# Rework of the tail of the mixture-of-experts phase: the last expert's down-projection, its scatter into the residual, and the final stores

A Trainium2 kernel in Tile, reviewed for correctness before it was run.

## The reference

~~~python
import math
import jax
import jax.numpy as jnp
from jax import lax
import numpy as np
D_MODEL = 1024
BATCH = 1
SEQ = 256
DEPTH = 2
N_MIXERS = 2
CONV_WIDTH = 3
N_HEADS = 8
HEAD_DIM = 64
V_DIM = 2 * HEAD_DIM
ROPE_THETA = 500000.0
ROT_DIM = HEAD_DIM // 4
Q_BLOCK = 128
D_FF = 2816
N_EXPERTS = 8
TOP_K = 2
D_FF_EXPERT = 3584
RMS_EPS = 1e-6
N_CONV_LAYERS = (DEPTH + 1) // 2
N_ATTN_LAYERS = DEPTH // 2
kernel_name = 'hybrid_shortconv_diffattn_moe_encoder'
def rmsnorm(x, g):
    xf = x.astype(jnp.float32)
    y = xf * lax.rsqrt(jnp.mean(xf * xf, axis=-1, keepdims=True) + RMS_EPS)
    return (y * g.astype(jnp.float32)).astype(x.dtype)
def swiglu(h, w1, w3, w2):
    return (jax.nn.silu(h @ w1) * (h @ w3)) @ w2
def short_conv_mixer(h, w_in, conv_w, w_out):
    S = h.shape[1]
    b_gate, c_gate, v = jnp.split(h @ w_in, 3, axis=-1)
    u = c_gate * v
    pad = CONV_WIDTH // 2
    up = jnp.pad(u, ((0, 0), (pad, pad), (0, 0)))
    conv = sum(up[:, j:j + S] * conv_w[j] for j in range(CONV_WIDTH))
    return (b_gate * conv) @ w_out
def rope_partial(t, cos, sin):
    half = ROT_DIM // 2
    t1 = t[..., :half]
    t2 = t[..., half:ROT_DIM]
    return jnp.concatenate([t1 * cos - t2 * sin, t2 * cos + t1 * sin, t[..., ROT_DIM:]], axis=-1)
def diff_attention(h, positions, w_in, q_norm, k_norm, lam_q1, lam_k1, lam_q2, lam_k2, subln, w_out, lambda_init):
    Bsz, S, _ = h.shape
    q, k, v = jnp.split(h @ w_in, 3, axis=-1)
    q = rmsnorm(q.reshape(Bsz, S, N_HEADS, 2, HEAD_DIM), q_norm)
    k = rmsnorm(k.reshape(Bsz, S, N_HEADS, 2, HEAD_DIM), k_norm)
    v = v.reshape(Bsz, S, N_HEADS, V_DIM)
    inv_freq = ROPE_THETA ** (-jnp.arange(0, ROT_DIM, 2, dtype=jnp.float32) / ROT_DIM)
    ang = positions.astype(jnp.float32)[..., None] * inv_freq
    cos = jnp.cos(ang)[:, :, None, None, :].astype(h.dtype)
    sin = jnp.sin(ang)[:, :, None, None, :].astype(h.dtype)
    q = rope_partial(q, cos, sin) * (HEAD_DIM ** -0.5)
    k = rope_partial(k, cos, sin)
    lam = (jnp.exp(jnp.sum(lam_q1.astype(jnp.float32) * lam_k1.astype(jnp.float32)))
           - jnp.exp(jnp.sum(lam_q2.astype(jnp.float32) * lam_k2.astype(jnp.float32)))
           + lambda_init)
    n_blk = S // Q_BLOCK
    qb = q.reshape(Bsz, n_blk, Q_BLOCK, N_HEADS, 2, HEAD_DIM).transpose(1, 0, 2, 3, 4, 5)
    def block(q_blk):
        s = jnp.einsum('bqhcd,bkhcd->bhcqk', q_blk, k).astype(jnp.float32)
        p = jax.nn.softmax(s, axis=-1)
        a = p[:, :, 0] - lam * p[:, :, 1]
        return jnp.einsum('bhqk,bkhe->bqhe', a.astype(v.dtype), v)
    o = lax.map(block, qb)
    o = o.transpose(1, 0, 2, 3, 4).reshape(Bsz, S, N_HEADS, V_DIM)
    o = rmsnorm(o, subln) * (1.0 - lambda_init)
    return o.reshape(Bsz, S, N_HEADS * V_DIM) @ w_out
def moe_swiglu(h, router, w1, w3, w2):
    Bsz, S, D = h.shape
    t = h.reshape(Bsz * S, D)
    logits = (t @ router).astype(jnp.float32)
    top_v, top_i = lax.top_k(logits, TOP_K)
    gates = jax.nn.softmax(top_v, axis=-1)
    combine = jnp.sum(jax.nn.one_hot(top_i, N_EXPERTS, dtype=jnp.float32) * gates[..., None], axis=1)
    out = jnp.zeros_like(t)
    for e in range(N_EXPERTS):
        out = out + combine[:, e:e + 1].astype(t.dtype) * swiglu(t, w1[e], w3[e], w2[e])
    return out.reshape(Bsz, S, D)
def setup_inputs(seed: int = 0) -> dict:
    key = jax.random.key(seed)
    ks = iter(jax.random.split(key, 32))
    D = D_MODEL
    QKV = 2 * N_HEADS * HEAD_DIM * 2 + N_HEADS * V_DIM
    def nrm(shape, scale):
        return jax.random.normal(next(ks), shape, jnp.float32) * scale
    def gain(shape):
        return 1.0 + 0.05 * jax.random.normal(next(ks), shape, jnp.float32)
    return {
        'x': jax.random.normal(next(ks), (BATCH, SEQ, D), jnp.float32),
        'positions': jnp.broadcast_to(jnp.arange(SEQ, dtype=jnp.int32), (BATCH, SEQ)),
        'norm_mix': gain((DEPTH, D)),
        'norm_ffn': gain((DEPTH, D)),
        'conv_in': nrm((N_CONV_LAYERS, D, 3 * D), D ** -0.5),
        'conv_w': nrm((N_CONV_LAYERS, CONV_WIDTH, D), CONV_WIDTH ** -0.5),
        'conv_out': nrm((N_CONV_LAYERS, D, D), D ** -0.5),
        'attn_in': nrm((N_ATTN_LAYERS, D, QKV), D ** -0.5),
        'q_norm': gain((N_ATTN_LAYERS, HEAD_DIM)),
        'k_norm': gain((N_ATTN_LAYERS, HEAD_DIM)),
        'lam_q1': nrm((N_ATTN_LAYERS, HEAD_DIM), 0.1),
        'lam_k1': nrm((N_ATTN_LAYERS, HEAD_DIM), 0.1),
        'lam_q2': nrm((N_ATTN_LAYERS, HEAD_DIM), 0.1),
        'lam_k2': nrm((N_ATTN_LAYERS, HEAD_DIM), 0.1),
        'subln': gain((N_ATTN_LAYERS, V_DIM)),
        'attn_out': nrm((N_ATTN_LAYERS, N_HEADS * V_DIM, D), (N_HEADS * V_DIM) ** -0.5),
        'ffn_w1': nrm((N_CONV_LAYERS, D, D_FF), D ** -0.5),
        'ffn_w3': nrm((N_CONV_LAYERS, D, D_FF), D ** -0.5),
        'ffn_w2': nrm((N_CONV_LAYERS, D_FF, D), D_FF ** -0.5),
        'router': nrm((N_ATTN_LAYERS, D, N_EXPERTS), D ** -0.5),
        'moe_w1': nrm((N_ATTN_LAYERS, N_EXPERTS, D, D_FF_EXPERT), D ** -0.5),
        'moe_w3': nrm((N_ATTN_LAYERS, N_EXPERTS, D, D_FF_EXPERT), D ** -0.5),
        'moe_w2': nrm((N_ATTN_LAYERS, N_EXPERTS, D_FF_EXPERT, D), D_FF_EXPERT ** -0.5),
    }
def reference(x, positions, norm_mix, norm_ffn, conv_in, conv_w, conv_out, attn_in, q_norm, k_norm,
              lam_q1, lam_k1, lam_q2, lam_k2, subln, attn_out, ffn_w1, ffn_w3, ffn_w2,
              router, moe_w1, moe_w3, moe_w2):
    for i in range(DEPTH):
        j = i // N_MIXERS
        h = rmsnorm(x, norm_mix[i])
        if i % N_MIXERS == 0:
            x = x + short_conv_mixer(h, conv_in[j], conv_w[j], conv_out[j])
        else:
            lambda_init = 0.8 - 0.6 * math.exp(-0.3 * i)
            x = x + diff_attention(h, positions, attn_in[j], q_norm[j], k_norm[j], lam_q1[j], lam_k1[j],
                                   lam_q2[j], lam_k2[j], subln[j], attn_out[j], lambda_init)
        h = rmsnorm(x, norm_ffn[i])
        f = i // 2
        if i % 2 == 0:
            x = x + swiglu(h, ffn_w1[f], ffn_w3[f], ffn_w2[f])
        else:
            x = x + moe_swiglu(h, router[f], moe_w1[f], moe_w3[f], moe_w2[f])
    return x
_drawn_inputs = setup_inputs
def setup_inputs(seed=0):
    import zlib
    import numpy as np
    out = dict(_drawn_inputs(seed))
    spreads = {}
    factors = {'lam_q1': 3.224, 'lam_k1': 8.0, 'lam_q2': 2.744, 'lam_k2': 5.128}
    for name, (base, spread) in spreads.items():
        noise = np.random.default_rng([zlib.crc32(name.encode()), seed]).standard_normal(out[name].shape)
        drawn = base * np.exp(spread * noise) if base else spread * noise
        out[name] = jnp.asarray(drawn.astype(out[name].dtype))
    for name, factor in factors.items():
        out[name] = (out[name] * factor).astype(out[name].dtype)
    return out
~~~

## The kernel before

This version passed the check below.

Parts that the change does not touch are left out, as marked.

~~~python
import math
from contextlib import ExitStack
import numpy as np
import concourse.bass as bass
import concourse.tile as tile
from concourse import mybir
from concourse.bass import ds
from concourse._compat import with_exitstack
F32 = mybir.dt.float32
F32R = mybir.dt.float32r
I32 = mybir.dt.int32
BF16 = mybir.dt.bfloat16
AF = mybir.ActivationFunctionType
OP = mybir.AluOpType
AX = mybir.AxisListType
ET = mybir.EngineType
PSUM = bass.MemoryType.PSUM
P = 128
D = 1024
KD = D // P
NT = 256
NB = NT // P
DFF = 2816
KF = DFF // P
NE = 8
DFE = 3584
KE = DFE // P
NH = 8
HD = 64
ROT = 16
THETA = 500000.0
EPS = 1e-6
LAMBDA_INIT = 0.8 - 0.6 * math.exp(-0.3 * 1)
UNIT = 2048
RAW = 7
SPL = 4
HIS = SPL + 1
GT = 15
GB = 3
HB = 1
NARROW = 64
ORDER = (0, 7, 1, 6, 2, 5, 3, 4)
WIDE = 4
# ... lines 44 to 58 left out
def kernel_body(ctx: ExitStack, tc: tile.TileContext, x_in, positions, norm_mix, norm_ffn, conv_in,
# ... lines 60 to 62 left out
    V, S, T = nc.vector, nc.scalar, nc.tensor
    const = ctx.enter_context(tc.tile_pool(name="const", bufs=1))
    small = ctx.enter_context(tc.tile_pool(name="small", bufs=2))
    rawp = ctx.enter_context(tc.tile_pool(name="raw", bufs=RAW))
    splp = ctx.enter_context(tc.tile_pool(name="spl", bufs=SPL))
    work = ctx.enter_context(tc.tile_pool(name="work", bufs=2))
    psum = ctx.enter_context(tc.tile_pool(name="psum", bufs=4, space=PSUM))
    def mm_bank(name="mm"):
        return psum.tile([P, 512], F32, name=name, tag="mm", bufs=4)
    def yd_bank(name="yd"):
        return psum.tile([P, 512], F32, name=name, tag="yd", bufs=2)
    def tp_bank(name="tp"):
        return psum.tile([P, 512], F32, name=name, tag="tp", bufs=2)
    def tok(b):
        return slice(b * P, (b + 1) * P)
    def bcast(ap, off, n):
        return bass.AP(tensor=ap.tensor, offset=ap.offset + off, ap=[[0, P], [1, n]])
# ... lines 80 to 82 left out
    class Stream:
        def __init__(self, units, whole=0):
            self.units = units
            self.whole = whole
            self.raw = {}
            self.high = {}
# ... lines 89 to 93 left out
        def dma_to(self, j):
            while self.nd <= min(j, len(self.units) - 1):
                src, nk, nf = self.units[self.nd]
                src = src()
                r = rawp.tile([P, UNIT], F32, name="raw", tag="raw")
                rv = r[:, :nk * nf].rearrange("p (k f) -> p k f", k=nk)
                parts = 2 if self.nd == len(self.units) - 1 else 1
                for i in range(parts):
                    k = slice(i * nk // parts, (i + 1) * nk // parts)
                    nc.sync.dma_start(rv[:, k], src[:, k])
                self.raw[self.nd] = r
                self.nd += 1
        def high_to(self, j):
            while self.nh <= min(j, len(self.units) - 1):
                i = self.nh
                self.dma_to(i)
                _, nk, nf = self.units[i]
                hi = splp.tile([P, UNIT], F32R, name="whi", tag="whi", bufs=HIS)
                for c in self.pieces(i):
                    S.activation(hi[:, c], self.raw[i][:, c], AF.Copy)
                self.high[i] = hi
                self.nh += 1
        def pieces(self, i):
            _, nk, nf = self.units[i]
            n = nk * nf
            step = n if i >= self.whole else n // 2
            return [slice(c, c + step) for c in range(0, n, step)]
        def split_to(self, j):
            while self.ns <= min(j, len(self.units) - 1):
                i = self.ns
                self.high_to(i)
                _, nk, nf = self.units[i]
                r, hi = self.raw.pop(i), self.high.pop(i)
                lo = splp.tile([P, UNIT], F32R, name="wlo", tag="wlo", bufs=SPL)
                for c in self.pieces(i):
# ... lines 129 to 131 left out
                self.dma_to(i + RAW)
        def get(self, i):
            self.split_to(i)
            return self.spl[i]
        def release(self):
            self.spl.pop(self.done)
            self.done += 1
            self.split_to(self.done - 1 + SPL)
            self.high_to(self.done - 1 + HIS)
    def cols(w, c0, cw, k0, nk):
        def src():
            a = w() if callable(w) else w
            return a[k0 * P:(k0 + nk) * P, c0:c0 + cw].rearrange("(k p) f -> p k f", p=P)
        return (src, nk, cw)
# ... lines 146 to 149 left out
    ai, ao = attn_in[0], attn_out[0]
    units = []
    for j in range(4):
        for part in (1, 2, 0):
            units.append(cols(ci, part * D + j * 256, 256, 0, KD))
    units += down_units(co, 0, KD)
    FCH = [(c0, min(512, DFF - c0)) for c0 in range(0, DFF, 512)]
    FPARTS = [(0, 3), (3, len(FCH))]
    for n0, n1 in FPARTS:
        for c0, cw in FCH[n0:n1]:
            nk = min(KD, UNIT // cw)
            for w in (f1, f3):
                for k0 in range(0, KD, nk):
                    units.append(cols(w, c0, cw, k0, nk))
        units += down_units(f2, 4 * n0, min(4 * n1, KF))
    for c0 in (0, 1024, 2048, 512, 1536, 2560):
        for k0 in (0, 4):
            units.append(cols(ai, c0, 512, k0, 4))
    units += down_units(ao, 0, KD)
    ECH = DFE // 512
    LAG = 2
    def stage_units(up, w2):
        us = []
        for n in range(ECH):
            for w in up:
                for k0 in (0, 4):
                    us.append(cols(w, n * 512, 512, k0, 4))
            if n >= LAG and w2 is not None:
                us += down_units(w2, 4 * (n - LAG), 4 * (n - LAG) + 4)
        return us + (down_units(w2, KE - 4 * LAG, KE) if w2 is not None else [])
    chosen = {}
    def expert_of(i):
# ... lines 182 to 184 left out
    def weights_of(w, i):
        return lambda: w[0, ds(expert_of(i), 1)].rearrange("o k f -> (o k) f")
    def expert_weights(i):
        if i == 0:
            return [w[0, 0] for w in (moe_w1, moe_w3, moe_w2)]
        return [weights_of(w, i) for w in (moe_w1, moe_w3, moe_w2)]
    n_static = len(units)
    w2 = None
    for i in range(NE):
        *up, w2_next = expert_weights(i)
        units += stage_units(up, w2)
        w2 = w2_next
    units += stage_units((), w2)
    st = Stream(units, n_static)
    x = const.tile([P, NB, D], F32)
    xf = x_in.rearrange("o (b p) d -> (o b) p d", p=P)
    outf = out.rearrange("o (b p) d -> (o b) p d", p=P)
    gains = {}
    def load_gain(key, ap, row, eng=nc.gpsimd):
        g = work.tile([P, D], F32, name="gain", tag="gain", bufs=1)
# ... lines 205 to 207 left out
    hp = phases.enter_context(tc.tile_pool(name="hp", bufs=1))
    ph1 = ctx.enter_context(ExitStack())
    p1 = ph1.enter_context(tc.tile_pool(name="p1", bufs=1))
    p1s = ph1.enter_context(tc.tile_pool(name="p1s", bufs=1))
    jp = p1.tile([P, P], I32)
    nc.gpsimd.iota(jp, pattern=[[1, P]], base=0, channel_multiplier=-1)
    ident = const.tile([P, P], F32)
    V.tensor_scalar(ident, jp, 0.0, None, op0=OP.is_equal)
    nc.sync.dma_start(x[:, 0, :], xf[0])
    nc.sync.dma_start(x[:, 1, :], xf[1])
    load_gain("conv", norm_mix, 0, nc.sync)
    st.dma_to(4)
    rows = p1.tile([24, P], F32)
    nc.sync.dma_start(rows, conv_w.rearrange("o l (k p) -> (o l k) p", p=P))
    posi = p1s.tile([P, NB], I32)
    nc.sync.dma_start(posi, positions.rearrange("o (b p) -> p (o b)", p=P))
    rows2 = p1.tile([3 + KD, P], F32)
    for c in range(2):
        nc.sync.dma_start(rows2[0:1, c * HD:(c + 1) * HD], q_norm)
        nc.sync.dma_start(rows2[1:2, c * HD:(c + 1) * HD], k_norm)
    nc.sync.dma_start(rows2[2:3, :], subln)
    nc.sync.dma_start(rows2[3:3 + KD, :], norm_ffn[1:2].rearrange("l (k p) -> (l k) p", p=P))
    grot = p1s.tile([P, 2, ROT], F32)
    lams = p1.tile([P, 4, HD], F32)
    nc.sync.dma_start(grot[:, 0, :], bcast(q_norm, 0, ROT))
    nc.sync.dma_start(grot[:, 1, :], bcast(k_norm, 0, ROT))
    for i, a in enumerate((lam_q1, lam_k1, lam_q2, lam_k2)):
        nc.sync.dma_start(lams[:, i, :], bcast(a, 0, HD))
    rsb = p1s.tile([P, KD, NE], F32)
    nc.sync.dma_start(rsb, router[0].rearrange("(k p) e -> p k e", p=P))
    st.dma_to(RAW - 1)
    warm = const.tile([P, 1], F32)
    V.memset(warm, 0.0)
    S.activation(warm, warm, AF.Silu)
    slot1 = const.tile([P, P], F32)
    nc.gpsimd.iota(slot1, pattern=[[1, P]], base=1, channel_multiplier=0, allow_small_or_imprecise_dtypes=True)
    jme = p1s.tile([P, NE, NE], F32)
    nc.gpsimd.iota(jme, pattern=[[-1, NE], [1, NE]], base=0, channel_multiplier=0,
                   allow_small_or_imprecise_dtypes=True)
    lower = const.tile([P, NE, NE], F32)
    tri = const.tile([P, P], BF16)
    ones = const.tile([P, P], BF16)
    def rsqrt(m, n, out=None):
        def t_(name, dt=F32):
            return small.tile([P, n], dt, name=name, tag=f"{name}{n}")
# ... lines 253 to 255 left out
        def times(out, a, c, y):
            if n == 1:
                V.scalar_tensor_tensor(out, a, c, y, op0=OP.mult if c is m else OP.add, op1=OP.mult)
            elif c is m:
                V.tensor_tensor(out, a, m, op=OP.mult)
                V.tensor_tensor(out, out, y, op=OP.mult)
            else:
                V.scalar_tensor_tensor(out, a, c, y, op0=OP.add, op1=OP.mult)
        r, p, q, y1 = t_("rt"), t_("rp"), t_("rq"), t_("rz")
        times(r, y, m, y)
        V.tensor_scalar(p, r, 0.375, -1.25, op0=OP.mult, op1=OP.add)
        V.tensor_tensor(q, p, r, op=OP.mult)
        times(y1, q, 1.875, y)
        r, p, y2 = t_("rt"), t_("rp"), t_("ry2") if out is None else out
        times(r, y1, m, y1)
        V.tensor_scalar(p, r, -0.5, 1.5, op0=OP.mult, op1=OP.add)
        V.tensor_tensor(y2, p, y1, op=OP.mult)
        return y2
    ys = {}
    def squares(b, i, y, ss):
        c = slice(i * 512, (i + 1) * 512)
        S.activation(y[:, c], x[:, b, c], AF.Square, scale=D ** -0.5, accum_out=ss[:, i:i + 1])
    def norm_begin():
        return work.tile([P, D], F32, name="y", tag="y"), small.tile([P, 2], F32, name="ss", tag="ss")
    def rstd_of(ss, out=None):
        m = small.tile([P, 1], F32, name="ms", tag="ms")
        V.tensor_scalar(m, ss[:, 0:1], ss[:, 1:2], EPS, op0=OP.add, op1=OP.add)
        return rsqrt(m, 1, out)
    def norm_pre(b, key):
# ... lines 285 to 288 left out
        for i in range(2):
            c = slice(i * 512, (i + 1) * 512)
            V.scalar_tensor_tensor(y[:, c], x[:, b, c], rstd, gains[key][:, c], op0=OP.mult, op1=OP.mult)
        ys[b] = y
    def transpose4(src, c0=0):
        tp = tp_bank()
        for c in range(4):
            T.transpose(tp[:, c * P:(c + 1) * P], src[:, (c0 + c) * P:(c0 + c + 1) * P], ident)
        return tp.rearrange("p (c t) -> p c t", c=4)
    def norm_T(b, hh, hl):
        for q in range(2):
            c = slice(4 * q, 4 * q + 4)
            split(hh[:, c, tok(b)], hl[:, c, tok(b)], transpose4(ys[b], 4 * q))
    def proj(outs, xt, w, tsl, first, last, c0=0, cw=None):
        hi, lo = w
        cw = cw or hi.shape[2] // len(outs)
        nk = hi.shape[1]
        for kk in range(nk):
            *xs, c = xt(kk)
            a = xs[0][:, c, tsl]
            passes = [(a, hi), (a, lo)] + [(x[:, c, tsl], hi) for x in xs[1:]]
            for j, (l, m) in enumerate(passes):
                for i, o in enumerate(outs):
                    T.matmul(o, lhsT=l, rhs=m[:, kk, c0 + i * cw:c0 + (i + 1) * cw], start=first and kk + j == 0,
                             stop=last and kk == nk - 1 and j == len(passes) - 1)
    def whole(xs, k0=0):
        return lambda k: (*xs, k0 + k)
    def chunked(tiles, k0):
        return lambda k: (*tiles[(k0 + k) // 4], (k0 + k) % 4)
    def order(n, lead_in, lead_out):
        lead_out = min(lead_out, n - lead_in)
        seq = []
        for i0, i1, step in ((0, lead_in, lead_in), (lead_in, n - lead_out, 1), (n - lead_out, n, lead_out)):
            for i in range(i0, i1, max(step, 1)):
                for b in range(NB):
                    seq += [(b, j) for j in range(i, i + step)]
        return seq
    def add_x(b, banks, halves=(0, 1)):
# ... lines 327 to 330 left out
    class Down:
        def __init__(self, u0, nu, xt):
            self.u0, self.nu, self.xt = u0, nu, xt
            self.banks = {}
        def step(self, b, i):
            if i == 0:
                f = yd_bank if b == 0 else mm_bank
# ... lines 338 to 341 left out
            if b == NB - 1:
                st.release()
        def last(self, b, n, then=lambda half: None, hold=False):
            for half in range(2):
                for i in range(self.nu - n, self.nu):
# ... lines 347 to 354 left out
    def hpair():
        return (hp.tile([P, KD, NT], F32R, name="hh", tag="hh"), hp.tile([P, KD, NT], F32R, name="hl", tag="hl"))
# ... lines 357 to 362 left out
    with ph1:
# ... lines 364 to 372 left out
        cw_col = const.tile([P, 24], F32)
        V.tensor_copy(cw_col, tpc[:, 0:24])
        def gtile():
            return (p1.tile([P, 4, NT], F32R, name="gh", tag="gh", bufs=GB),
                    p1.tile([P, 4, NT], F32R, name="gl", tag="gl", bufs=GB))
# ... lines 378 to 392 left out
        for j in range(4):
            pc = cproj(3 * j)
            csb = work.tile([P, 512], F32, name="csb", tag="w0")
# ... lines 396 to 398 left out
            u = work.tile([P, 2, NT], F32, name="u", tag="w1")
            V.tensor_tensor(u.rearrange("p m t -> p (m t)"), pv, csb, op=OP.mult)
            cv = work.tile([P, 2, NT], F32, name="cv", tag="w1")
# ... lines 402 to 408 left out
            z = work.tile([P, 2, NT], F32, name="z", tag="w0")
# ... lines 410 to 415 left out
        u0 = 12
        def finish(dn, seq, key, nxt, hh, hl):
            for n, (b, i) in enumerate(seq):
                if b < HB and i >= dn.nu - 3:
# ... lines 420 to 432 left out
        for part, (n0, n1) in enumerate(FPARTS):
# ... lines 434 to 438 left out
            def ffn_unit(b, i):
# ... lines 440 to 449 left out
                if which == 1:
                    s1b[b] = work.tile([P, 512], F32, name="s1", tag="w0")
                    S.activation(s1b[b][:, :cw], o, AF.Silu)
                    return
                g = work.tile([P, 512], F32, name="g", tag="w1")
# ... lines 455 to 482 left out
    with ExitStack() as ph:
        p2 = ph.enter_context(tc.tile_pool(name="p2", bufs=1))
        qT = p2.tile([P, NH, NT], F32, name="qT")
        kT = p2.tile([P, NH, NT], F32, name="kT", tag="kT")
# ... lines 487 to 489 left out
        def qk_unit(b, i):
# ... lines 491 to 499 left out
            if name == "v":
                if j == 0:
                    vt[b] = work.tile([P, D], F32, name="vt", tag="y")
                S.activation(vt[b][:, j * 512:(j + 1) * 512], bank, AF.Copy)
                return
            if (name, b) == ("q", 0):
                ssd[j] = small.tile([P, 32], F32, name="ss32", tag="ss32")
            t = p2.tile([P, 8, HD], F32, name="qkn", tag="t2k", bufs=6)
            S.activation(t.rearrange("p a d -> p (a d)"), bank, AF.Copy)
            sq = work.tile([P, 8, HD], F32, name="sq", tag="w0")
# ... lines 510 to 513 left out
        def qk_norm(j):
            m = small.tile([P, 32], F32, name="m32", tag="m32")
            V.tensor_scalar(m, ssd[j], EPS, None, op0=OP.add)
            rstd = rsqrt(m, 32)
            H = ROT // 2
            for b in range(NB):
                for nm, o, (c, s) in (("q", 16 * b, rope_q), ("k", 16 * b + 8, rope_k)):
                    t = qkn[b, nm, j]
                    V.tensor_tensor(t, t, rstd[:, o:o + 8].unsqueeze(2).to_broadcast([P, 8, HD]), op=OP.mult)
                    rr = work.tile([P, 2, 8, ROT], F32, name="rot", tag="w0")
# ... lines 524 to 538 left out
        def scores(i):
            b, h = steps[i]
            nmx = small.tile([P, 2], F32, name="nmx", tag="nmx")
            p = p2.tile([P, 2, NT], F32, name="p", tag="t2k", bufs=6)
            sm = small.tile([P, 2], F32, name="sm", tag="sm", bufs=4)
# ... lines 544 to 551 left out
        def weigh(i):
            p, sm = pr.pop(i)
            r = small.tile([P, 2], F32, name="r", tag="r", bufs=4)
            V.reciprocal(r, sm)
            w = small.tile([P, 1], F32, name="w", tag="w")
# ... lines 557 to 560 left out
        def weights_T(i):
# ... lines 562 to 565 left out
            aT = work.tile([P, NT], F32, name="aT", tag="w0")
            S.activation(aT, tp[:, :NT], AF.Copy)
            av[i] = (aT, r, tp)
        def attend(i):
# ... lines 570 to 576 left out
            if h % 4 == 0:
                osb[b, c] = work.tile([P, 4, P], F32, name="osb", tag="w1")
                oss[b, c] = small.tile([P, 4], F32, name="os", tag="os")
# ... lines 580 to 582 left out
            if h % 4 == 3:
                m = small.tile([P, 4], F32, name="m4", tag="m4")
# ... lines 585 to 587 left out
        def o_T(b, q):
# ... lines 589 to 591 left out
            V.scalar_tensor_tensor(ol[:, 4 * q:4 * q + 4, tok(b)], tv, gsub, o.bitcast(F32), op0=OP.mult,
                                   op1=OP.subtract)
        def step(i):
            weights_T(i)
            if i + 1 < 16:
# ... lines 597 to 641 left out
        rstdm = const.tile([P, NB], F32, name="rstdm")
        rstds = [rstdm[:, b:b + 1] for b in range(NB)]
        xt = p2.tile([P, NH, NT], F32, name="xt", tag="kT").rearrange("p h k -> p (h k)")
        logit = const.tile([P, NB, NE], F32, name="logit")
        sel1 = const.tile([P, NB, NE], F32, name="sel1")
        sel = const.tile([P, NB, NE], BF16, name="sel")
# ... lines 648 to 662 left out
        def rank_block(b):
# ... lines 664 to 666 left out
            gt = small.tile([P, NE, NE], F32, name="gt", tag="gt", bufs=2)
            eq = small.tile([P, NE, NE], F32, name="eq", tag="eq", bufs=2)
# ... lines 669 to 672 left out
            rank = small.tile([P, NE], F32, name="rank", tag="rank", bufs=2)
# ... lines 674 to 676 left out
        for q in range(2):
            route_half(0, q)
        def routing(half):
            route_half(1, half)
            if half == 0:
# ... lines 682 to 688 left out
    p3 = ctx.enter_context(tc.tile_pool(name="p3", bufs=1))
    p3s = ctx.enter_context(tc.tile_pool(name="p3s", bufs=1))
    slotn = p3.tile([P, P], F32)
    nc.gpsimd.iota(slotn, pattern=[[0, 2], [1, NARROW]], base=1, channel_multiplier=0,
                   allow_small_or_imprecise_dtypes=True)
    eids = p3s.tile([P, NE], F32)
# ... lines 695 to 698 left out
    def small2(name):
        return p3s.tile([P, NB], F32, name=name)
    def small8(name):
        return p3s.tile([P, NB, NE], F32, name=name)
    pp = tp_bank("pos")
    T.matmul(pp[:, 0:NE], lhsT=tri, rhs=sel[:, 0, :], start=True, stop=True)
    T.matmul(pp[:, NE:2 * NE], lhsT=ones, rhs=sel[:, 0, :], start=True, stop=False)
    T.matmul(pp[:, NE:2 * NE], lhsT=tri, rhs=sel[:, 1, :], start=False, stop=True)
    posm = small8("posm")
    V.scalar_tensor_tensor(posm, pp[:, :2 * NE].rearrange("p (b e) -> p b e", b=NB), 1.0, sel, op0=OP.add,
                           op1=OP.mult)
    def one_hot(e, slots, scale=None, table=None):
        table = posm if table is None else table
        pe = p3.tile([P, NB, P], F32, name="pe", tag="pe", bufs=2)
        for b in range(NB):
            if scale:
                late["V"] = V.tensor_scalar(pe[:, b, :], slots, table[:, b, e:e + 1], scale[b], op0=OP.is_equal,
                                            op1=OP.mult)
            else:
                V.tensor_scalar(pe[:, b, :], slots, table[:, b, e:e + 1], None, op0=OP.is_equal)
        return pe
    pending = []
    def in_units(n, fn):
        pending.append([n, fn])
    def unit_done():
# ... lines 724 to 729 left out
    def some(gen):
        prep.append(gen)
        def go():
            for _ in range(5):
                while prep and next(prep[0], prep) is prep:
                    prep.pop(0)
            if prep:
                in_units(1, go)
        if len(prep) == 1:
            in_units(1, go)
    def flush():
        while pending:
            unit_done()
    def gather(pe, later=lambda n, fn: fn()):
        xh = p3.tile([P, KD, P], F32R, name="xh", tag="xh", bufs=2)
        xl = p3.tile([P, KD, P], F32R, name="xl", tag="xl")
        def part(q):
            tp = tp_bank()
            for c in range(4):
                k = 4 * q + c
                for b in range(NB):
                    T.matmul(tp[:, c * P:(c + 1) * P], lhsT=hm[b][:, k * P:(k + 1) * P], rhs=pe[:, b, :],
                             start=b == 0, stop=b == NB - 1)
            later(1, lambda: split(xh[:, 4 * q:4 * q + 4, :], xl[:, 4 * q:4 * q + 4, :],
                                   tp.rearrange("p (c t) -> p c t", c=4)))
        part(0)
        later(1, lambda: part(1))
        return xh, xl
    def gather_narrow(pe):
        xp = p3.tile([P, KD, P], F32R, name="xp", tag="xh", bufs=2)
        tp = tp_bank()
        for k in range(KD):
            for b in range(NB):
                T.matmul(tp[:, k * NARROW:(k + 1) * NARROW], lhsT=hm[b][:, k * P:(k + 1) * P], rhs=pe[:, b, :NARROW],
                         start=b == 0, stop=b == NB - 1)
        in_units(1, lambda: split(xp[:, :, :NARROW], xp[:, :, NARROW:], tp.rearrange("p (k t) -> p k t", k=KD)))
        return (xp,)
    comb = small8("comb")
    def gates():
# ... lines 769 to 782 left out
        for b in range(NB):
            S.activation(e2[:, b:b + 1], dm[:, b:b + 1], AF.Exp, scale=rstds[b])
        g1 = small2("g1")
        V.tensor_scalar(g1, e2, 1.0, None, op0=OP.add)
# ... lines 787 to 801 left out
    over = p3s.tile([P, 1], I32, name="over")
    order_i = p3s.tile([P, NE], I32, name="order_i")
    chosen["tile"] = order_i
    posr, combr = small8("posr"), small8("combr")
    caps = p3s.tile([P, NE], F32, name="caps")
    def grid(name):
        return p3s.tile([P, NE, NE], F32, name=name)
    def rank_experts():
        cn = tp_bank("cnt")
        for b in range(NB):
            T.matmul(cn[:, :NE], lhsT=ones, rhs=sel[:, b, :], start=b == 0, stop=b == NB - 1)
        cnt = p3s.tile([P, NE], F32, name="cnt")
        V.tensor_copy(cnt, cn[:, :NE])
        yield
        key = p3s.tile([P, NE], F32, name="key")
# ... lines 817 to 831 left out
        rank = p3s.tile([P, NE], F32, name="rankc")
# ... lines 833 to 838 left out
        at = p3s.tile([P, NE], F32, name="at")
# ... lines 840 to 848 left out
        order_f = p3s.tile([P, NE], F32, name="order_f")
# ... lines 850 to 861 left out
        top = p3s.tile([P, 1], F32, name="top")
# ... lines 863 to 868 left out
    def route_back(pe, e, table, later=lambda n, fn: fn()):
        tp = tp_bank()
        for b in range(NB):
            T.transpose(tp[:, b * P:(b + 1) * P], pe[:, b, :], ident)
# ... lines 873 to 875 left out
        pT = p3.tile([P, NT], F32R, name="pT", tag="pT", bufs=2)
        gate = p3s.tile([P, 1], F32, name="gate", tag="gate", bufs=2)
        def out():
            S.activation(pT, tp[:, :NT], AF.Copy)
            V.tensor_copy(gate, tp[:, NT:NT + 1])
        later(1, out)
        return pT, gate
    def activate(h1, h3):
        g = work.tile([P, 512], F32, name="g", tag="w1")
        V.tensor_tensor(g, h3, h1, op=OP.mult)
        parts = (p3.tile([P, 4, P], F32R, name="gh3", tag="g3", bufs=GT),
                 p3.tile([P, 4, P], F32R, name="gl3", tag="g3", bufs=GT))
        def turn():
            tp = transpose4(g)
            in_units(1, lambda: split(*parts, tp))
        in_units(SPL, turn)
        return parts
    def activate_narrow(h1, h3):
        gp = p3.tile([P, 4, P], F32R, name="gp", tag="g3", bufs=GT)
        half = 4 * NARROW
        def turn():
            tp = tp_bank()
            for i, h in enumerate((h1, h3)):
                for c in range(4):
                    o = (4 * i + c) * NARROW
                    T.matmul(tp[:, o:o + NARROW], lhsT=h[:, c * P:(c + 1) * P], rhs=fold, start=True, stop=True)
            s1 = work.tile([P, half], F32, name="s1n", tag="w1")
            g = work.tile([P, half], F32, name="gn", tag="w1")
            def gated():
                S.activation(s1, tp[:, :half], AF.Silu)
                V.tensor_tensor(g, tp[:, half:], s1, op=OP.mult)
                in_units(SPL, lambda: split(gp[:, :, :NARROW], gp[:, :, NARROW:],
                                            g.rearrange("p (c t) -> p c t", c=4)))
            in_units(1, gated)
        in_units(2, turn)
        return (gp,)
    def stage(s, u0, xs, gt, hooks=(), then=None):
        narrow = xs is not None and len(xs) == 1
        hooks = dict(hooks)
        full = slice(0, P)
        made = {}
        u = u0
        yb = []
        def down(n):
            nonlocal u
            if gt is None:
                return
            if n == 0:
                yb.extend([yd_bank("y0"), yd_bank("y1")])
            for i in range(2):
                end = (n, i) == (ECH - 1, 1)
                if end and then:
                    for half in range(2):
                        proj([yb[half]], chunked(gt, 4 * n + 2 * i), s.get(u), full, False, True, half * 512, 512)
                        then(half, yb[half])
                else:
                    proj(yb, chunked(gt, 4 * n + 2 * i), s.get(u), full, n + i == 0, end)
                u += 1
                s.release()
                unit_done()
        for n in range(ECH):
            if xs is not None:
                h1, h3 = mm_bank("h1"), mm_bank("h3")
                for which, bank in ((1, h1), (3, h3)):
                    for half in range(2):
                        proj([bank], whole(xs, 4 * half), s.get(u), full, half == 0, half == 1)
                        u += 1
                        if which == 1 and half == 1:
                            s1 = work.tile([P, 512], F32, name="s1", tag="w0")
                            S.activation(s1, h1, AF.Copy if narrow else AF.Silu)
                        if which == 3 and half == 1:
                            if narrow:
                                s3 = work.tile([P, 512], F32, name="s3", tag="w0")
                                S.activation(s3, h3, AF.Copy)
                                made[n] = activate_narrow(s1, s3)
                            else:
                                made[n] = activate(s1, h3)
                        s.release()
                        unit_done()
                        at = (n, 2 * (which // 3) + half)
                        if at in hooks:
                            hooks[at]()
            if n >= LAG:
                down(n - LAG)
        for n in range(ECH - LAG, ECH):
            down(n)
        return u, made, yb
    class Back:
        def __init__(self, pT, gate):
            self.pT, self.gate = pT, gate
            self.yh = work.tile([P, D], F32R, name="yh", tag="gain", bufs=1)
            self.yl = p3.tile([P, D], F32R, name="yl", tag="yl")
        def scale(self, i, bank):
            c = slice(i * 512, (i + 1) * 512)
            S.activation(self.yh[:, c], bank, AF.Copy, scale=self.gate)
            V.scalar_tensor_tensor(self.yl[:, c], bank, self.gate, self.yh[:, c].bitcast(F32), op0=OP.mult,
                                   op1=OP.subtract)
        def scatter(self, b, i, bank_of=yd_bank, store=False):
            c = slice(i * 512, (i + 1) * 512)
            bank = bank_of("sct")
            T.matmul(bank, lhsT=self.pT[:, tok(b)], rhs=self.yh[:, c], start=True, stop=False)
            T.matmul(bank, lhsT=self.pT[:, tok(b)], rhs=self.yl[:, c], start=False, stop=True)
            V.tensor_tensor(x[:, b, c], bank, x[:, b, c], op=OP.add)
            if store:
                nc.sync.dma_start(outf[b][:, c], x[:, b, c])
    pe = one_hot(0, slot1, rstds)
    with tc.issue_after(late["S"].ins), tc.issue_after(late["V"].ins):
        st.release()
    xs = gather(pe)
    with tc.issue_after(late["S"].ins), tc.issue_after(late["V"].ins):
        st.release()
        st.release()
    for b in range(NB):
        S.activation(hm[b], hm[b], AF.Copy, scale=rstds[b])
    pe = one_hot(0, slot1)
    fold = p3.tile([P, P], F32, name="fold")[:, :NARROW]
    V.tensor_tensor(fold, ident[:, :NARROW], ident[:, NARROW:], op=OP.add)
    last = None
    def is_wide(e):
        return ORDER[e] < WIDE
    backs = {}
    gt, last = None, None
    with tc.manual_schedule(engines={ET.PE, ET.Activation, ET.DVE}):
        for e in range(NE + 1):
            box = {}
            def back(b, last=last, bank_of=yd_bank):
                if last is not None:
                    for i in range(2):
                        last.scatter(b, i, bank_of)
            def early(e=e):
                if e == 0:
                    some(gates())
                    some(rank_experts())
            def hot(e=e, pe=pe):
                backs[e] = route_back(pe, e, combr, in_units)
                if e + 1 < NE:
                    box["pe"] = one_hot(e + 1, slot1 if is_wide(e + 1) else slotn, table=posr)
            def ahead(e=e):
                if e + 1 < NE:
                    box["x"] = gather(box["pe"], in_units) if is_wide(e + 1) else gather_narrow(box["pe"])
            def final(half, bank, box=box):
                if half == 0:
                    box["y"] = Back(*backs.pop(NE - 1))
                box["y"].scale(half, bank)
                for b in range(NB):
                    box["y"].scatter(b, half, mm_bank, store=True)
            if e == NE:
                in_units(4, lambda: back(0, bank_of=mm_bank))
                in_units(6, lambda: back(1, bank_of=mm_bank))
            u0, gt, yb = stage(st, u0, xs, gt, {(0, 0): early, (0, 3): lambda: back(0), (1, 3): lambda: back(1),
                                                (4, 0): hot, (5, 1): ahead}, final if e == NE else None)
            if 0 < e < NE:
                last = Back(*backs.pop(e - 1))
                for i in range(2):
                    last.scale(i, yb[i])
            pe, xs = box.get("pe"), box.get("x")
    flag = nc.values_load(over[0:1, 0:1], min_val=0, max_val=1)
    with tc.If(flag > 0):
        V.tensor_tensor(posm, posm, caps[:, None, :].to_broadcast([P, NB, NE]), op=OP.subtract)
        with tc.For_i(0, 2, 1):
            with tc.For_i(0, NE, 1) as ei:
# ... lines 1037 to 1042 left out
                pT2, gate2 = route_back(pe2, 0, comb)
                u2, gt2, _ = stage(s2, 0, xs2, None)
                flush()
                _, _, yb2 = stage(s2, u2, None, gt2)
                y2 = Back(pT2, gate2)
                for i in range(2):
                    y2.scale(i, yb2[i])
                for b in range(NB):
                    for i in range(2):
                        y2.scatter(b, i)
                for t in (posm, comb):
                    sh = p3s.tile([P, NB, NE], F32, name="sh", tag="sh")
# ... lines 1055 to 1058 left out
        for b in range(NB):
            nc.sync.dma_start(outf[b], x[:, b, :])
def prepare_attention(g, got):
    nc, V, S, T = g["nc"], g["V"], g["S"], g["T"]
    rsb, jme, lower, jp, tri, ones = (g[n] for n in ("rsb", "jme", "lower", "jp", "tri", "ones"))
    p1, const, posi, grot, lams, rows2 = g["p1s"], g["const"], g["posi"], g["grot"], g["lams"], g["rows2"]
    H = ROT // 2
    freq = p1.tile([P, H], F32, name="freq")
# ... lines 1067 to 1069 left out
    posf = p1.tile([P, NB], F32, name="posf")
    V.tensor_copy(posf, posi)
    yield
    def t16(name):
        return p1.tile([P, NB, H], F32, name=name)
# ... lines 1075 to 1078 left out
    a1r = p1.tile([P, NB, H], F32R, name="a1r")
# ... lines 1080 to 1087 left out
    it = p1.tile([P, NB, H], I32, name="it")
    ft, r = t16("ft"), t16("r")
    def whole(t):
        V.tensor_copy(it, t)
        yield
# ... lines 1093 to 1096 left out
    for c in _turn_parts(6):
        for a in (a1, a2):
            V.tensor_scalar(r, a, c, None, op0=OP.mult)
            yield
            yield from whole(r)
            V.tensor_tensor(turns, turns, r, op=OP.add)
            yield
    yield from whole(turns)
    def wrap(t):
        V.tensor_scalar(ft, t, 0.5, None, op0=OP.is_gt)
# ... lines 1107 to 1118 left out
    sin, cos = t16("sin"), t16("cos")
    S.activation(sin, turns, AF.Sin, scale=2 * math.pi)
    S.activation(cos, ct, AF.Sin, scale=2 * math.pi)
    yield
    yield
    tabs = []
    for i in range(2):
        c = const.tile([P, NB, ROT], F32, name=f"cos{i}")
        s = const.tile([P, NB, ROT], F32, name=f"sin{i}")
# ... lines 1128 to 1138 left out
    yield
    tp = g["tp_bank"]()
    R = rows2.shape[0]
    T.transpose(tp[:, 0:R], rows2, g["ident"][:R, :R])
    gcol2 = const.tile([P, R], F32, name="gcol2")
    V.tensor_copy(gcol2, tp[:, 0:R])
    yield
    rg = const.tile([P, KD, NE], F32, name="rg")
# ... lines 1147 to 1154 left out
    gsub = const.tile([P, 1], F32, name="gsub")
    V.tensor_scalar(gsub, gcol2[:, 2:3], 1.0 - LAMBDA_INIT, None, op0=OP.mult)
    yield
    lj = p1.tile([P, HD], F32, name="lj")
    ls = p1.tile([P, 2], F32, name="ls")
# ... lines 1160 to 1163 left out
    le = p1.tile([P, 2], F32, name="le")
    S.activation(le, ls, AF.Exp)
    neglam = const.tile([P, 1], F32, name="neglam")
# ... lines 1167 to 1171 left out
_INS = ['x', 'positions', 'norm_mix', 'norm_ffn', 'conv_in', 'conv_w', 'conv_out', 'attn_in', 'q_norm', 'k_norm',
        'lam_q1', 'lam_k1', 'lam_q2', 'lam_k2', 'subln', 'attn_out', 'ffn_w1', 'ffn_w3', 'ffn_w2', 'router',
        'moe_w1', 'moe_w3', 'moe_w2']
_OUTS = [((1, 256, 1024), 'float32')]
def kernel(**inputs):
# ... lines 1177 to 1179 left out
    from concourse.bass_utils import run_bass_kernel_spmd as _run
    nc = _bacc.Bacc("TRN2", target_bir_lowering=False, num_devices=1, dynamic_dma_scratch_size=4096)
    arrays, args = {}, []
    for name in _INS:
        a = np.ascontiguousarray(inputs[name])
        arrays[f"in_{name}_dram"] = a
        args.append(nc.dram_tensor(f"in_{name}_dram", a.shape, _mybir.dt.from_np(a.dtype), kind="ExternalInput").ap())
    for i, (shape, dtype) in enumerate(_OUTS):
        dt = _mybir.dt.from_np(np.dtype(dtype))
        args.append(nc.dram_tensor(f"out_{i}_dram", shape, dt, kind="ExternalOutput").ap())
# ... lines 1190 to 1194 left out
~~~

## The change

The change shortens the serial tail after the last weight unit arrives. The second-to-last expert's scatter opens four accumulation groups in the `mm` banks while the last down-projection still runs in the `tp` banks. The last expert's scatter then adds into the same four banks, so each half block needs one add into `x` before it is stored. The last weight unit is split in two pieces so that its first half can be prepared as soon as its DMA lands, and the last expert gets its own high and low tiles so that it need not wait for the previous expert's.

~~~diff
--- before.py
+++ after.py
@@ -115,9 +115,9 @@
                 self.nh += 1
         def pieces(self, i):
             _, nk, nf = self.units[i]
             n = nk * nf
-            step = n if i >= self.whole else n // 2
+            step = n if self.whole <= i < len(self.units) - 1 else n // 2
             return [slice(c, c + step) for c in range(0, n, step)]
         def split_to(self, j):
             while self.ns <= min(j, len(self.units) - 1):
                 i = self.ns
@@ -908,9 +908,9 @@
                                             g.rearrange("p (c t) -> p c t", c=4)))
             in_units(1, gated)
         in_units(2, turn)
         return (gp,)
-    def stage(s, u0, xs, gt, hooks=(), then=None):
+    def stage(s, u0, xs, gt, hooks=(), bank_of=yd_bank):
         narrow = xs is not None and len(xs) == 1
         hooks = dict(hooks)
         full = slice(0, P)
         made = {}
@@ -920,17 +920,11 @@
             nonlocal u
             if gt is None:
                 return
             if n == 0:
-                yb.extend([yd_bank("y0"), yd_bank("y1")])
+                yb.extend([bank_of("y0"), bank_of("y1")])
             for i in range(2):
-                end = (n, i) == (ECH - 1, 1)
-                if end and then:
-                    for half in range(2):
-                        proj([yb[half]], chunked(gt, 4 * n + 2 * i), s.get(u), full, False, True, half * 512, 512)
-                        then(half, yb[half])
-                else:
-                    proj(yb, chunked(gt, 4 * n + 2 * i), s.get(u), full, n + i == 0, end)
+                proj(yb, chunked(gt, 4 * n + 2 * i), s.get(u), full, n + i == 0, (n, i) == (ECH - 1, 1))
                 u += 1
                 s.release()
                 unit_done()
         for n in range(ECH):
@@ -960,25 +954,29 @@
         for n in range(ECH - LAG, ECH):
             down(n)
         return u, made, yb
     class Back:
-        def __init__(self, pT, gate):
+        def __init__(self, pT, gate, final=False):
             self.pT, self.gate = pT, gate
-            self.yh = work.tile([P, D], F32R, name="yh", tag="gain", bufs=1)
-            self.yl = p3.tile([P, D], F32R, name="yl", tag="yl")
+            if final:
+                self.yh, self.yl = (work.tile([P, D], F32R, name=f"y{k}7", tag="y") for k in "hl")
+            else:
+                self.yh = work.tile([P, D], F32R, name="yh", tag="gain", bufs=1)
+                self.yl = p3.tile([P, D], F32R, name="yl", tag="yl")
         def scale(self, i, bank):
             c = slice(i * 512, (i + 1) * 512)
             S.activation(self.yh[:, c], bank, AF.Copy, scale=self.gate)
             V.scalar_tensor_tensor(self.yl[:, c], bank, self.gate, self.yh[:, c].bitcast(F32), op0=OP.mult,
                                    op1=OP.subtract)
-        def scatter(self, b, i, bank_of=yd_bank, store=False):
+        def spread(self, b, i, bank, first=True, last=True):
             c = slice(i * 512, (i + 1) * 512)
-            bank = bank_of("sct")
-            T.matmul(bank, lhsT=self.pT[:, tok(b)], rhs=self.yh[:, c], start=True, stop=False)
-            T.matmul(bank, lhsT=self.pT[:, tok(b)], rhs=self.yl[:, c], start=False, stop=True)
+            T.matmul(bank, lhsT=self.pT[:, tok(b)], rhs=self.yh[:, c], start=first, stop=False)
+            T.matmul(bank, lhsT=self.pT[:, tok(b)], rhs=self.yl[:, c], start=False, stop=last)
+        def scatter(self, b, i):
+            c = slice(i * 512, (i + 1) * 512)
+            bank = yd_bank("sct")
+            self.spread(b, i, bank)
             V.tensor_tensor(x[:, b, c], bank, x[:, b, c], op=OP.add)
-            if store:
-                nc.sync.dma_start(outf[b][:, c], x[:, b, c])
     pe = one_hot(0, slot1, rstds)
     with tc.issue_after(late["S"].ins), tc.issue_after(late["V"].ins):
         st.release()
     xs = gather(pe)
@@ -997,12 +995,12 @@
     gt, last = None, None
     with tc.manual_schedule(engines={ET.PE, ET.Activation, ET.DVE}):
         for e in range(NE + 1):
             box = {}
-            def back(b, last=last, bank_of=yd_bank):
+            def back(b, last=last):
                 if last is not None:
                     for i in range(2):
-                        last.scatter(b, i, bank_of)
+                        last.scatter(b, i)
             def early(e=e):
                 if e == 0:
                     some(gates())
                     some(rank_experts())
@@ -1012,19 +1010,28 @@
                     box["pe"] = one_hot(e + 1, slot1 if is_wide(e + 1) else slotn, table=posr)
             def ahead(e=e):
                 if e + 1 < NE:
                     box["x"] = gather(box["pe"], in_units) if is_wide(e + 1) else gather_narrow(box["pe"])
-            def final(half, bank, box=box):
-                if half == 0:
-                    box["y"] = Back(*backs.pop(NE - 1))
-                box["y"].scale(half, bank)
-                for b in range(NB):
-                    box["y"].scatter(b, half, mm_bank, store=True)
+            ends = {}
+            def spread_first(b, last=last, ends=ends):
+                for i in range(2):
+                    ends[b, i] = mm_bank("end")
+                    last.spread(b, i, ends[b, i], last=False)
             if e == NE:
-                in_units(4, lambda: back(0, bank_of=mm_bank))
-                in_units(6, lambda: back(1, bank_of=mm_bank))
+                in_units(4, lambda: spread_first(0))
+                in_units(6, lambda: spread_first(1))
             u0, gt, yb = stage(st, u0, xs, gt, {(0, 0): early, (0, 3): lambda: back(0), (1, 3): lambda: back(1),
-                                                (4, 0): hot, (5, 1): ahead}, final if e == NE else None)
+                                                (4, 0): hot, (5, 1): ahead}, tp_bank if e == NE else yd_bank)
+            if e == NE:
+                end = Back(*backs.pop(NE - 1), final=True)
+                for i in range(2):
+                    end.scale(i, yb[i])
+                for i in range(2):
+                    c = slice(i * 512, (i + 1) * 512)
+                    for b in range(NB):
+                        end.spread(b, i, ends[b, i], first=False)
+                        V.tensor_tensor(x[:, b, c], ends[b, i], x[:, b, c], op=OP.add)
+                        nc.sync.dma_start(outf[b][:, c], x[:, b, c])
             if 0 < e < NE:
                 last = Back(*backs.pop(e - 1))
                 for i in range(2):
                     last.scale(i, yb[i])
~~~

## The check

The check is the build for the chip, then a run in the instruction-level simulator with its race detector on. The run must end, and the outputs must be finite and agree with the reference within bounds. The ways it can end:

A. it passes
B. a data race: two accesses to the same memory (SBUF, PSUM or DRAM) that nothing orders, a PSUM bank conflict among them
C. a semaphore race: a wait that different increments can meet, or an increment or clear that is not ordered with a wait and can change what the wait sees
D. deadlock or hang: instructions wait on each other for ever, whether the build finds the cycle, the simulator stops, or the run times out
E. NaN or inf turns up in an output or on the way
F. wrong values: finite, but they differ from the reference by more than the check allows
G. a read of memory that was never written or still holds another tile's data, or an access out of bounds
H. the build refuses the kernel: no space, an operand or instruction that the hardware rules do not allow, or a check of the builder such as low-precision accumulation
I. the chip stops the program with an error

## The review, before the run

**PSUM `tp`, 2 banks.** The last stage takes both banks through `bank_of("y0")` and `bank_of("y1")` and holds them to the end, so a later `tp_bank()` would deadlock.
- At e = 8 `xs` is None, so no hook runs.
- Expert 7 is narrow, because `ORDER[7]` is 4 and `WIDE` is 4. Its last `activate_narrow` is made just before the final up unit's `unit_done`.
- Seven `unit_done` calls then remain in stage 7: that one plus two each for `down(4)`, `down(5)` and `down(6)`.
- `turn` takes its bank at the second and `gated` reads it at the third. The split at about the seventh needs no bank.
- `route_back` ran at (4, 0). Safe.

**PSUM `mm`, 4 banks.** `spread_first(0)` and `spread_first(1)` take two each, at units 4 and 6 of 14. Stage 7's last `h1` and `h3` were already copied out by `S.activation`. Nothing else takes an `mm` bank until the `If`. Safe.

**Accumulation groups.** Each `ends[b, i]` has its own bank. The flags run start=True, False, False, then False with stop=True. No other start touches those banks in between. Safe.

**Python capture.** `last` and `ends` are bound as defaults. At e = 8 `last` is expert 6's `Back`, and `backs.pop(7)` is the new one. `scatter(b, i)` in the overflow path matches the new signature. Safe.

**`pieces`.** The last unit gives two slices of 1024, matching the two DMA parts. Both `high_to` and `split_to` iterate over `pieces`. The overflow stream, with `whole=0`, also splits only its last unit. Safe.

**Stores.** Each DMA follows the add into the same slice of `x`. The stores inside the `If` repeat the earlier pattern. The fp32 sum order changes only slightly.

**SBUF, tag `y` of `work`, 2 slots.** This place deserves the least trust. The final `Back` writes two [P, D] tiles, `yh7` and `yl7`, so it needs both slots. Earlier holders are the norm tiles and `vt`. The open question is `hm[0]` and `hm[1]`, whose allocation is not shown.

Each `hm[b]` is indexed over 1024 fp32 columns, so the pair takes 8192 bytes per partition. A byte count shows where it can live during the expert phase:
- `raw` is 7 × 8192 = 57344.
- `whi` and `wlo` are 9 × 8192 = 73728.
- `work` is 4096 + 8192 + 4096 + 4096 = 20480.
- `const` is about 11200, with `x` at 8192.
- `p3` is about 52224: 15 `g3` tiles of 2048, two `xh`, `xl`, `yl`, `pe`, `pT`, `slotn` and `fold`.

The sum is about 214976. The Trainium skill's "SBUF — State Buffer" page gives 224 KiB active, and the kernel reserves 4096, leaving 225280. A separate 8192 for `hm` leaves about 2.1 KB for all of `small` and `p3s`, which need more. So `hm` almost certainly occupies the `y` slots, as `norm_begin` suggests. It would also explain why the old `Back` borrowed `gain` and paid 4 KiB for `yl` when `y` looked idle.

`hm` is not dead after expert 7's gather. The overflow path under `tc.If(flag > 0)` builds `xs2` from `pe2`. Only `hm` holds the normalised input by then, since `x` already carries expert outputs. Those reads are traced whether or not the flag is set at run time.

`hm`'s release therefore waits for reads inside the `If`. The first write of `yh7`, `S.activation(self.yh[:, c], bank, ...)` in `end.scale`, waits for that release and precedes the `If` in program order. Inside the expert loop PE, Activation and DVE are held to written order by `tc.manual_schedule`, but the `If` stands outside it. The final adds into `x`, which the overflow path also updates, wait on that write too. That is a cycle over slots, and the build finds it whatever the routing.

If `hm` sits elsewhere after all, nothing else found here fails.

Chances: A 0.17, B 0.02, C 0.01, D 0.70, E 0.01, F 0.02, G 0.04, H 0.03, I 0.00.

Forecast: D

## The result

The version deadlocked.

~~~text
DeadlockException: Deadlock detected!
Tile yh7_11051 (needed by I-11053, InstActivation from kernel.py::967) is waiting for a slot of tag 'y' of pool 'work' (bufs=2); all of that tag's slots are held by y_3903, y_3949.
If the tiles on a line above must be live at the same time, raise bufs= for their tag or give some of them another tag.
  line 1197, in kernel: with _tile.TileContext(nc) as tc:
~~~

## The repair

A later version passed the same check. Against the failing version:

~~~diff
--- before.py
+++ after.py
@@ -952,31 +952,31 @@
             if n >= LAG:
                 down(n - LAG)
         for n in range(ECH - LAG, ECH):
             down(n)
         return u, made, yb
     class Back:
         def __init__(self, pT, gate, final=False):
             self.pT, self.gate = pT, gate
             if final:
-                self.yh, self.yl = (work.tile([P, D], F32R, name=f"y{k}7", tag="y") for k in "hl")
-            else:
-                self.yh = work.tile([P, D], F32R, name="yh", tag="gain", bufs=1)
-                self.yl = p3.tile([P, D], F32R, name="yl", tag="yl")
+                self.y = [[p3.tile([P, 512], F32R, name=f"y{k}7", tag="g3", bufs=GT) for k in "hl"] for _ in range(2)]
+                return
+            yh = work.tile([P, D], F32R, name="yh", tag="gain", bufs=1)
+            yl = p3.tile([P, D], F32R, name="yl", tag="yl")
+            self.y = [[t[:, i * 512:(i + 1) * 512] for t in (yh, yl)] for i in range(2)]
         def scale(self, i, bank):
-            c = slice(i * 512, (i + 1) * 512)
-            S.activation(self.yh[:, c], bank, AF.Copy, scale=self.gate)
-            V.scalar_tensor_tensor(self.yl[:, c], bank, self.gate, self.yh[:, c].bitcast(F32), op0=OP.mult,
-                                   op1=OP.subtract)
+            yh, yl = self.y[i]
+            S.activation(yh, bank, AF.Copy, scale=self.gate)
+            V.scalar_tensor_tensor(yl, bank, self.gate, yh.bitcast(F32), op0=OP.mult, op1=OP.subtract)
         def spread(self, b, i, bank, first=True, last=True):
-            c = slice(i * 512, (i + 1) * 512)
-            T.matmul(bank, lhsT=self.pT[:, tok(b)], rhs=self.yh[:, c], start=first, stop=False)
-            T.matmul(bank, lhsT=self.pT[:, tok(b)], rhs=self.yl[:, c], start=False, stop=last)
+            yh, yl = self.y[i]
+            T.matmul(bank, lhsT=self.pT[:, tok(b)], rhs=yh, start=first, stop=False)
+            T.matmul(bank, lhsT=self.pT[:, tok(b)], rhs=yl, start=False, stop=last)
         def scatter(self, b, i):
             c = slice(i * 512, (i + 1) * 512)
             bank = yd_bank("sct")
             self.spread(b, i, bank)
             V.tensor_tensor(x[:, b, c], bank, x[:, b, c], op=OP.add)
     pe = one_hot(0, slot1, rstds)
     with tc.issue_after(late["S"].ins), tc.issue_after(late["V"].ins):
         st.release()
     xs = gather(pe)
~~~

## Why

**The lines.** The change gives the last expert's `Back` its own pair of tiles: `self.yh, self.yl = (work.tile([P, D], F32R, name=f"y{k}7", tag="y") for k in "hl")`. Tag `y` of pool `work` has two slots (`bufs=2`), so both would have to be free. The message says both are held, by `y_3903` and `y_3949`.

**The holders.** The only printed site that makes a tile named `y` is `norm_begin`. The attention phase also takes this tag, as `vt[b]` for the two token blocks, and so fills both slots. Two `y` tiles written before that and still held would have stopped `vt` first. The holders are therefore norm tiles written after `vt`, which points to the norm feeding the mixture of experts. Its result is read as `hm[b]`, for example `lhsT=hm[b][:, k * P:(k + 1) * P]` in `gather`. The line that binds `hm` is left out, so this identity is inferred.

**Order in the code.**
1. The holders are written before the expert loop. They are read by `gather` and `gather_narrow` during the loop.
2. At `e == NE`, after `stage` returns, `end.scale(0, yb[0])` makes the first write of `yh7`. Line 967 of the changed file is `S.activation(self.yh[:, c], bank, AF.Copy, scale=self.gate)`, the line that the tool names.
3. Later still comes `with tc.If(flag > 0):`. It builds `xs2` for `stage(s2, 0, xs2, None)`. The construction falls in left-out lines, but as far as the printed code shows, the tokens to gather are by then held only in `hm`.

**Who waits for whom.** A slot returns when every accessor of its tile is done, and the accessors inside the `If` are traced whether or not the flag is set. So `yh7` waits for the holders, and the holders wait for the `If`. The `If` is scheduled as one unit. Its `y2.scatter(b, i)` updates `x` after the final adds `V.tensor_tensor(x[:, b, c], ends[b, i], x[:, b, c], op=OP.add)`, and those need `yh7`. The loop closes on every build, whatever the routing.

**The repair.** The curing line makes the final tiles from another tag: `p3.tile([P, 512], F32R, name=f"y{k}7", tag="g3", bufs=GT)`, four in all. A slot of `g3` already holds `[P, 4, P]`, the same 2048 bytes per partition, so no space is added.

There is room. Expert 7 is narrow and holds 7 of the 15 slots, and expert 6's 14 were consumed in stage 7. That leaves 8 slots for 4 tiles. Every reader of those 7 comes earlier in the code.

This is a cure: the final write no longer waits for a slot that `hm` holds. The `self.y` lists and the edits to `scale` and `spread` follow from storing halves, and the other experts keep `gain` and `yl`. The `tp_bank` outputs, the split accumulation through `ends` and the change to `pieces` stay as they were, and the repaired version passed, so they were not the fault.

**Not settled.** The tool prints the waiter and the holders, not the edge that closes the cycle. The `If` stands outside the `tc.manual_schedule` region, so the written order kept there is not that edge; the dependence through `x` is the likely one. Keeping `gain` and `yl` for the final `Back`, or raising `bufs` for `y`, was not run.

## On a chip

The build itself stops, so no program exists that could hang on a chip. If the slots had been handed over without the wait, the final tiles would overwrite `hm`, and the overflow path would gather wrong data whenever the flag was set. That second part is inferred from the code; nothing shown runs it.

## The review in hindsight

The review was right in letter and mechanism. The deciding step was to ask who holds the two `y` slots at the end, and then to note that "`hm` is not dead after expert 7's gather" because the overflow path is traced in any case.

With the binding of `hm` left out, the review located it by a byte count: a separate 8192 bytes would leave "about 2.1 KB for all of `small` and `p3s`". That count rests on rounded figures for `const`. The tool's holder names now point the same way directly, since `name="y"` is printed only in `norm_begin`.

One flaw is small. The review takes it that the overflow path's gather reads `hm`, although that call is in left-out lines. Its argument, that `x` already carries expert outputs, is sound but remains an inference.

## What to carry to other kernels

When a change puts a new tile on an existing tag, list every tile already on that tag and find the last access to it in the whole program, including rarely taken branches. A branch that almost never runs still holds its inputs' slots until its accesses to them are done. A tag that looks idle in the main path is not free if a later `If` reads the tiles that hold all of its slots; look instead for a tag where enough slots come free before the new tile's first write, because the tiles written earlier on it have their last accesses before that point, as with `g3` in the repair. Check too that the new tile's own last reader comes before any later use of that tag needs the slot.
